# A change to a kernel

A Trainium2 kernel in raw Bass. Each change is traced through the code before it is run; then its result is given, and at the end why.

## The inputs

From the reference program:

~~~python
D_MODEL = 1024
BATCH = 1
SEQ = 256
DEPTH = 2
N_HEADS = 16
HEAD_DIM = D_MODEL // N_HEADS
Q_BLOCK = 128
POOL_WINDOWS = (2, 4, 8, 16)
N_POOL_GROUPS = len(POOL_WINDOWS)
POOL_CH = D_MODEL // N_POOL_GROUPS
N_EXPERTS = 32
N_EXPERT_GROUPS = 4
EXPERTS_PER_GROUP = N_EXPERTS // N_EXPERT_GROUPS
TOPK_GROUPS = 1
TOP_K = 2
D_FF_EXPERT = D_MODEL // 2
EXPERT_BLOCK = 256
N_MIXERS = 2
N_ATTN = (DEPTH + 1) // 2
N_POOL = DEPTH // 2
RMS_EPS = 1e-6
N_EVEN = (DEPTH + 1) // 2
N_ODD = DEPTH // 2
M_WIDTH = D_MODEL // 2
M_HEADS = 4
M_HEAD_DIM = M_WIDTH // M_HEADS
M_CONV = 4
QKV_BLOCK = 4
M_CHUNK = 64
S_WIDTH = D_MODEL // 2
S_GROUP = 16
S_GROUPS = S_WIDTH // S_GROUP
S_STATE = 64
DT_MIN = 1e-3
DT_MAX = 1e-1
IN_EVEN = 2 * M_WIDTH + S_WIDTH
MIX_EVEN = M_WIDTH + S_WIDTH
H_EXPAND = 128
H_HEADS = D_MODEL // H_EXPAND
H_WIDTH = H_HEADS * H_EXPAND
H_CHUNK = 64
IN_ODD = 4 * H_WIDTH
D_FF = -(-8 * D_MODEL // (3 * 256)) * 256
EPS = 1e-6
_drawn_inputs = setup_inputs
def setup_inputs(seed=0):
    out = dict(first_inputs(seed))
    for name, value in second_inputs(seed + 1).items():
        if name != "x":
            out[name + "_2"] = value
    return out
def setup_inputs(seed=0):
    import zlib
    import numpy as np
    out = dict(_drawn_inputs(seed))
    spreads = {}
    factors = {'ab_conv_b_2': 4.808,
     'ab_a_re_2': 200.0,
     'ab_b_glu_2': 27.221,
     'c_lb_raw_2': 7.749,
     'ab_a_im_2': 31.6,
     'ab_log_dt_2': 34.472,
     'ab_b_re_2': 43.696,
     'ab_b_im_2': 43.944,
     'ab_c_re_2': 43.12,
     'ab_c_im_2': 44.504}
    for name, (base, spread) in spreads.items():
        noise = np.random.default_rng([zlib.crc32(name.encode()), seed]).standard_normal(out[name].shape)
        drawn = base * np.exp(spread * noise) if base else spread * noise
        out[name] = __import__('jax').numpy.asarray(drawn.astype(out[name].dtype))
    for name, factor in factors.items():
        out[name] = (out[name] * factor).astype(out[name].dtype)
    return out
~~~

## The kernel

This version passes the check below. Parts that the changes do not touch are left out, as marked.

~~~python
from contextlib import ExitStack
import numpy as np
import concourse.bass as bass
from concourse import mybir
ALU = mybir.AluOpType
ACT = mybir.ActivationFunctionType
F32 = mybir.dt.float32
I32 = mybir.dt.int32
U32 = mybir.dt.uint32
AX = mybir.AxisListType
P = 128
D = 1024
S = 256
TT = S // P
KD = D // P
# ... lines 16 to 29 left out
S_WIDTH, S_GROUPS, S_STATE, S_GROUP = 512, 32, 64, 16
# ... lines 31 to 71 left out
VECTORS = [
    ("ada_b", 96), ("norm_mix_g", 16), ("c", 8), ("c_g_gain_2", 8),
    ("norm_g_2", 64), ("ab_conv_w_2", 16), ("c_lb_raw_2", 16), ("ab_conv_b_2", 4),
# ... lines 75 to 84 left out
class WeightRing:
    def __init__(self, buffer, landed, used):
# ... lines 87 to 93 left out
        self.next = 0
# ... lines 95 to 105 left out
    def take(self, pe, key):
        n = self.next
        self.next += 1
        want, _, k, m = self.units[n]
        assert want == key, (want, key)
        pe.wait_ge(self.landed[self.slots[n]], self.landed_at[n])
        return self.view(n, k, m)
def columns(w, c0, n):
    return w[:, c0:c0 + n].rearrange("(k p) n -> p k n", p=P)
def build_program(nc, A, out):
    with ExitStack() as ctx:
# ... lines 117 to 124 left out
        hT = sb("hT", [P, KD, S])
# ... lines 126 to 131 left out
        ps = ctx.enter_context(nc.psum_tensor("ps", [P, 8, 512], F32))
# ... lines 133 to 146 left out
        def col(name, i, n=1):
            return cols[:, col_at[name] + i:col_at[name] + i + n]
# ... lines 149 to 151 left out
            def take(*shape, dt=F32):
                n = int(np.prod(shape))
                v = arena[:, at[0]:at[0] + n]
                at[0] += n
                assert at[0] <= limit, at
                if dt is not F32:
                    v = v.bitcast(dt)
                names = "abcd"[:len(shape)]
                return v.rearrange(f"p ({' '.join(names)}) -> p {' '.join(names)}",
                                   **dict(zip(names, shape))) if len(shape) > 1 else v
# ... lines 162 to 166 left out
        ring = WeightRing(ring_buffer, weights_landed, weights_used)
        chain = {}
        uses = {"norm": 0, "scaled norm": 0, "turned norm": 0, "normed residual": 0}
# ... lines 170 to 174 left out
        def run_stages(name, eng):
            for n, f in enumerate(programs[name]):
# ... lines 177 to 191 left out
        def keep_busy(pe, count, bank):
            for _ in range(count):
                pe.matmul(ps[:, bank, 0:S], const("upto"), consts[:, 0:S], start=True, stop=True, skip_group_check=True)
# ... lines 195 to 197 left out
        take = carve()
# ... lines 199 to 218 left out
        def start_act(act):
# ... lines 220 to 223 left out
            act.activation(col("c", 0, 8), col("c", 0, 8), ACT.Silu)
# ... lines 225 to 233 left out
        take = carve(TABLES, 17 * 1024)
# ... lines 235 to 237 left out
        take = carve(LOW, TABLES)
        cosT, sinT = take(S_PAIRS, S), take(S_PAIRS, S)
        take = carve(LOW)
        pool_row, pool_w, pool_gain = take(D), take(KD, 256), take(D)
        take = carve(14720)
        router, router_bias = take(KD, N_EXPERTS), take(N_EXPERTS)
        router_loaded = sem("router_loaded")
        def s5_parameters():
# ... lines 246 to 251 left out
            c_in = take(2, 4, S_STATE)
# ... lines 253 to 259 left out
            def s5_loads(pool):
# ... lines 261 to 266 left out
                for n, name in enumerate(("ab_b_re_2", "ab_b_im_2")):
                    pool.dma_start(b_in[:, n, :, :], A[name][0].rearrange("(r g) n p -> (g n) r p", g=2)).then_inc(s5_wide_loaded, 16)
                for n, name in enumerate(("ab_c_re_2", "ab_c_im_2")):
                    pool.dma_start(c_in[:, n, :, :], A[name][0].rearrange("(c g) p n -> (g p) c n", c=4)).then_inc(s5_wide_loaded, 16)
# ... lines 271 to 320 left out
            def s5_second(pool):
# ... lines 322 to 331 left out
                for n in range(2):
# ... lines 333 to 336 left out
                    for g in range(2):
                        ins = pool.tensor_scalar(wide[:, :, g, :], c_in[:, n], const("odd16")[:, g:g + 1], 1.0 - 2.0 * n,
# ... lines 339 to 360 left out
        def s5_tables(pool):
            v = chain["pool"]
            R = S_PAIRS
            half_tmp = hT.rearrange("p k s -> p (k s)").rearrange("p (q s) -> p q s", q=S_PAIRS)
# ... lines 365 to 389 left out
        take = carve()
# ... lines 391 to 393 left out
        def spread(dve):
            v = chain["dve"]
            v(dve.memset(spread_c, 0.0))
            dve.tensor_copy(spread_c[:, :, WIDE - 1], col("c", 0, 8)).then_inc(c_spread, 1)
# ... lines 398 to 425 left out
        def condition_finish(dve, count, layer, n0, n1):
# ... lines 427 to 431 left out
            v(dve.tensor_tensor(by_row(flat)[:, n0:n1, :],
                                ps[:, COND, 0:48].rearrange("p (j n) -> p n j", j=4)[:, 0:n1 - n0, :],
                                by_row(col("ada_b", 48 * layer, 48))[:, n0:n1, :], ALU.add))
# ... lines 435 to 437 left out
            if n0 == 0:
                ins = dve.scalar_tensor_tensor(out=gain[:, layer, 0, :], in0=mod[:, layer, 1, :], scalar=1.0,
                                               in1=col("norm_mix_g", 8 * layer, 8), op0=ALU.add, op1=ALU.mult)
# ... lines 441 to 456 left out
        norm_signals = [sem(f"norm_{n}") for n in ("summed", "meaned", "rooted", "scaled", "turned")]
        x_ready, h_act, h_dve, h_first = sem("x_ready"), sem("h_act"), sem("h_dve"), sem("h_first")
# ... lines 459 to 462 left out
        class norm_steps:
            def __init__(self, scale_cols=None, shift_cols=None, turn=True, by4=False, x_at=None, bank=4, scaled=True):
                self.scale_cols, self.shift_cols, self.by4, self.x_at, self.bank = scale_cols, shift_cols, by4, x_at, bank
                self.u, self.turns = TT * uses["norm"], 4 * uses["turned norm"]
                self.scaled = TT * uses["scaled norm"]
                uses["norm"] += 1
                uses["turned norm"] += turn
# ... lines 470 to 473 left out
            def turned_to(self, k, t):
                on_dve = k in self.BY_DVE
                at = (self.BY_DVE if on_dve else self.BY_ACT).index(k) * P
                return hT[:, k, t * P:(t + 1) * P], ps[:, self.bank + 2 * t + on_dve, at:at + P]
# ... lines 478 to 484 left out
            def act_out(self, act, t):
                act.wait_ge(norm_signals[4], self.turns + 2 * t + 1)
                for k in self.BY_ACT:
                    o, i = self.turned_to(k, t)
                    act.activation(o, i, ACT.Identity, scale=self.scale_cols[:, k:k + 1],
# ... lines 490 to 503 left out
            def dve_out(self, dve, t):
                dve.wait_ge(norm_signals[4], self.turns + 2 * t + 2)
                for k in self.BY_DVE:
                    o, i = self.turned_to(k, t)
                    c = self.scale_cols[:, k:k + 1]
# ... lines 509 to 524 left out
        def first_norm():
# ... lines 526 to 539 left out
            def act_(act):
# ... lines 541 to 547 left out
            def dve_(dve):
# ... lines 549 to 555 left out
            stage(pe_, act_, dve_)
        head_norm_signals = [sem("heads_meaned"), sem("heads_rooted")]
        log_sigmoid_signals = [sem("log_sigmoid_exp"), sem("log_sigmoid_ln")]
        def attention():
# ... lines 560 to 575 left out
            v_tok = take(TT, D)
# ... lines 577 to 591 left out
            def proj_pe(pe):
                for c in range(4):
                    w = ring.take(pe, ("attn_in", c))
                    for j in range(4):
                        n = 4 * c + j
                        bank_free(pe, n)
                        for k in range(KD):
                            ins = pe.matmul(ps[:, n % BANKS, 0:S], w[:, k, j * P:(j + 1) * P], hT[:, k, :],
# ... lines 600 to 605 left out
                for c in range(4, 6):
                    w = ring.take(pe, ("attn_in", c))
                    for t in range(TT):
                        n = 16 + 2 * (c - 4) + t
                        bank_free(pe, n)
                        for k in range(KD):
                            ins = pe.matmul(ps[:, n % BANKS, :], hT[:, k, t * P:(t + 1) * P], w[:, k, :],
# ... lines 613 to 619 left out
                for t in range(TT):
                    for k in range(KD):
                        ins = pe.matmul(ps[:, 20 % BANKS, t * 16:(t + 1) * 16], hT[:, k, t * P:(t + 1) * P], w[:, k, :],
# ... lines 623 to 625 left out
            def take_projection(eng, n, copy):
# ... lines 627 to 629 left out
                else:
                    c, t = divmod(n - 16, 2)
                    copy(v_tok[:, t, c * 512:(c + 1) * 512], ps[:, n % BANKS, :]).then_inc(p_taken, 1)
# ... lines 633 to 685 left out
            turned, copied, mixed, stored = sem("attn_turned"), sem("attn_copied"), sem("attn_mixed"), sem("attn_stored")
# ... lines 687 to 701 left out
            def weigh(pe, i):
# ... lines 703 to 710 left out
                ins.then_inc(turned, 1)
            def mix(pe, i):
# ... lines 713 to 716 left out
                for j in range(2):
                    h = 2 * pair + j
                    for kt in range(qt + 1):
                        m = j * (qt + 1) + kt
                        ins = pe.matmul(ps[64 * j:64 * j + 64, 6, 0:P], v_tok[:, kt, h * 64:(h + 1) * 64],
# ... lines 722 to 726 left out
            def heads_pe(pe):
# ... lines 728 to 740 left out
                for t in range(TT):
                    for c, w in enumerate(units):
# ... lines 743 to 750 left out
            def heads_act(act):
                for i in range(N):
# ... lines 753 to 755 left out
                    if i >= 2:
                        act.wait_ge(turned, i - 1)
# ... lines 758 to 760 left out
            def heads_dve(dve, after):
                v = chain["dve"]
                for i in range(N + 3):
# ... lines 764 to 782 left out
                    if 2 <= i < N + 2:
                        m = i - 2
                        n = 2 * (m // 8 + 1) * P
                        dve.wait_ge(turned, m + 1)
# ... lines 787 to 814 left out
        quad_signals = [sem("quad_" + n) for n in (
            "picked", "weighted", "w_turned", "w_copied", "g_ready", "u_ready", "silu_done", "prod_done", "gathered",
# ... lines 817 to 819 left out
        def experts(layer, lead):
            lead_pe, lead_act, lead_dve, lead_pool, x_at = lead
            norm = norm_steps(gain[:, layer, 1, :], mod[:, layer, 3, :], by4=True, x_at=x_at)
            turns = uses["turned norm"]
# ... lines 824 to 888 left out
            def route_pe(pe):
                pe.wait_ge(router_loaded, 32)
                wait_h(pe, turns)
                for r in range(2):
                    for g in range(4):
                        ins = pe.matmul(ps[32 * g:32 * g + 32, 0, 0:S], router[:, 4 * r + g, :], hT[:, 4 * r + g, :],
# ... lines 895 to 903 left out
                keep_busy(pe, 9 if layer else 2, 0)
# ... lines 905 to 1087 left out
            (picked, weighted, w_turned, w_copied, g_ready, u_ready, silu_done, prod_done, gathered, xa_taken, xb_taken,
# ... lines 1089 to 1116 left out
            def quads_pe(pe):
                pe.drain().then_inc(combined, 1)
                keep_busy(pe, 5, 0)
# ... lines 1120 to 1130 left out
                def up(i, u0, phase, tokens, bank, ready, freed=weights_used, one=None):
# ... lines 1132 to 1141 left out
                    if phase:
                        ins.then_inc(ready, 1)
# ... lines 1144 to 1151 left out
                def down(i, phase, tokens, banks, freed=weights_used, one=None):
                    halves = [w.rearrange("p (k n) -> p k n", k=2) for h in range(2) for w in unit(i, 8 + 2 * phase + h, freed or one or weights_used)]
                    for half, bank in enumerate(banks):
# ... lines 1155 to 1166 left out
                def combine(b, weights, values, opens=False, freed=weights_used):
                    if opens:
                        pe.wait_ge(gates_taken, rows[-1][0])
                    for half in range(2):
                        pe.wait_ge(y_taken, 2 * b + (2 * j0 + 3 + half))
                        for t in range(TT):
                            ins = pe.matmul(ps[:, 2 * half + t, :], weights[:, t, :], values[:, half * 512:(half + 1) * 512],
# ... lines 1174 to 1236 left out
                ring.next += UNITS * FIRST_QUADS
# ... lines 1238 to 1245 left out
            def quads_act(act):
# ... lines 1247 to 1255 left out
                def silu(b, to, bank):
                    act.wait_ge(g_ready, i0 + b + 1)
                    act.activation(to, ps[:, bank, :], ACT.Silu).then_inc(silu_done, 1)
                def quad(i, b, overflow=False):
                    silu(b, silu_g, BG)
                    take_half(b + 1, xgT)
                def wide_quad(b):
                    take_half(b + 1, xgT_b)
                    silu(b, silu_g, BG)
                    silu(b + 1, silu_b, BXA)
                    take_half(b + 2, xgT)
                silu(0, silu_g, BG)
# ... lines 1268 to 1270 left out
                each_quad(act, quad, ((silu_done, 1), (xb_taken, 1)))
            def quads_dve(dve):
# ... lines 1273 to 1278 left out
                def build(count, between=None):
                    for n, a in enumerate((part, part2)):
# ... lines 1281 to 1284 left out
                    for n, a in enumerate((part, part2)):
# ... lines 1286 to 1303 left out
                def multiply(b, gated, bank, to=prod):
                    dve.wait_ge(silu_done, i0 + b + 1)
# ... lines 1306 to 1350 left out
            def all_pe(pe):
                lead_pe(pe)
                norm.pe_turn(pe, 0)
                keep_busy(pe, 6, norm.bank + 2)
                norm.pe_turn(pe, 1)
                keep_busy(pe, 3, 0)
# ... lines 1357 to 1372 left out
            def all_pool(pool):
# ... lines 1374 to 1377 left out
                if layer:
                    pool.wait_ge(combined, j0 + 1 + WIDE_QUAD + 2)
                    pool.dma_start(gates[:, 0, :], A["norm_final_g"].partition_broadcast(P)).then_inc(final_gain_loaded, 16)
                    for n, name in enumerate(("ab_wq_2", "ab_wk_2", "ab_wv_2")):
# ... lines 1382 to 1404 left out
        def pooling():
            norm = norm_steps(turn=False, x_at=new_x())
            scale_cols = gain[:, 1, 0, :]
            x_at = new_x()
            def channel(k):
                return hT[:, k, :], ps[:, 4 + k // 2, (k % 2) * S:(k % 2 + 1) * S], scale_cols[:, k:k + 1]
            def pe_(pe):
                keep_busy(pe, 10, 4)
# ... lines 1413 to 1423 left out
                for t in range(TT):
                    for g in range(4):
                        pe.wait_ge(*((pooled_act, 2 * (g // 2) + 2) if g % 2 else (pooled_dve, 2 * (g // 2) + 2)))
                        for k in range(2):
                            ins = pe.matmul(ps[:, 2 * (g // 2) + t, (g % 2) * 256:(g % 2 + 1) * 256],
                                            hT[:, 2 * g + k, t * P:(t + 1) * P], pool_w[:, 2 * g + k, :],
                                            start=(k == 0), stop=(k == 1))
                    ins.then_inc(pool_y, 1)
            def act_(act):
# ... lines 1433 to 1440 left out
            def dve_(dve, after):
# ... lines 1442 to 1455 left out
            return pe_, act_, dve_, None, x_at
        def final_norm():
            last = norm_steps(turn=False, x_at=new_x(), scaled=False)
            norm = norm_steps(col("norm_g_2", 0, 8), x_at=new_x())
            def pe_(pe):
                keep_busy(pe, 16, norm.bank)
                for t in range(TT):
                    norm.pe_turn(pe, t)
            def act_(act):
                for t in range(TT):
                    last.act_square(act, t)
                for t in range(TT):
                    last.act_root(act, t)
                for t in range(TT):
                    norm.act_square(act, t)
                    norm.act_root(act, t)
                for t in range(TT):
                    norm.act_out(act, t)
            def dve_(dve):
                add_from_psum(dve)
                dve.wait_ge(final_gain_loaded, 16)
                for t in range(TT):
                    last.dve_root(dve, t)
                    dve.scalar_tensor_tensor(out=x[:, t, :], in0=x[:, t, :], scalar=last.column(3, t), in1=gates[:, 0, :],
                                             op0=ALU.mult, op1=ALU.mult).then_inc(x_ready, 1)
                norm.dve_scale(dve, 0)
                norm.dve_scale(dve, 1)
                for t in range(TT):
                    norm.dve_out(dve, t)
            stage(pe_, act_, dve_)
        residual_signals = [sem(f"residual_{n}") for n in (
# ... lines 1487 to 1493 stand in the diff
            base = 4 * n
            ssq, ms, rt, rstd = small[:, 52:56], small[:, 56:58], small[:, 58:60], small[:, 60:62]
            u = TT * n
            if scale_cols is not None:
                turns = uses["turned norm"]
                uses["turned norm"] += 1
            halves = [slice(512 * half, 512 * half + 512) for half in range(2)]
            each = 1 if scale_cols is None else 2
# ... lines 1502 to 1509 stand in the diff
                    ins = act.activation(xn[:, t, halves[half]], ps[:, 2 * half + t, :], ACT.Square,
                                         accum_out=ssq[:, 2 * half + t:2 * half + t + 1])
                ins.then_inc(summed, 1)
                act.wait_ge(meaned, at(t))
                act.activation(rt[:, t:t + 1], ms[:, t:t + 1], ACT.Sqrt).then_inc(rooted, 1)
                if scale_cols is None:
                    return
                act.wait_ge(x_ready, x_at + t)
                act.activation(xn[:, t, :], x[:, t, :], ACT.Square, accum_out=ssq[:, t:t + 1]).then_inc(summed, 1)
# ... lines 1519 to 1525 stand in the diff
                v = chain["dve"]
                dve.wait_ge(summed, at(t))
                m, r = ms[:, t:t + 1], rstd[:, t:t + 1]
                v(dve.tensor_tensor(m, ssq[:, t:t + 1], ssq[:, 2 + t:3 + t], ALU.add))
                dve.tensor_scalar(m, m, 1.0 / D, EPS, ALU.mult, ALU.add).then_inc(meaned, 1)
                dve.wait_ge(rooted, at(t))
                v(dve.reciprocal(r, rt[:, t:t + 1]))
                if t == 0:
                    dve.wait_ge(gain_loaded, 16 * (n + 1))
                for half in range(2):
                    ins = dve.scalar_tensor_tensor(out=xn[:, t, halves[half]], in0=ps[:, 2 * half + t, :], scalar=r,
                                                   in1=row_gain[:, halves[half]], op0=ALU.mult, op1=ALU.mult)
                v(ins)
                dve.tensor_tensor(x[:, t, :], x[:, t, :], xn[:, t, :], ALU.add).then_inc(x_ready, 1)
                if scale_cols is None:
                    return
                dve.wait_ge(summed, at(t) + 1)
                dve.tensor_scalar(m, ssq[:, t:t + 1], 1.0 / D, EPS, ALU.mult, ALU.add).then_inc(meaned, 1)
                dve.wait_ge(rooted, at(t) + 1)
# ... lines 1545 to 1551 stand in the diff
                if scale_cols is None:
# ... lines 1553 to 1564 stand in the diff
                    act_tile(act, t)
            def dve_(dve):
# ... lines 1567 to 1574 stand in the diff
                    for c, w in enumerate(units):
                        for k in range(KD):
                            ins = pe.matmul(ps[:, 2 * c + t, :], fT[:, k, t * P:(t + 1) * P], w[:, k, :],
                                            start=(k == 0), stop=(k == KD - 1))
                        ins.then_inc(block_ready, 1)
                        if t == TT - 1:
                            release(pe)
                for t in range(TT):
                    pe_tile(pe, t)
# ... lines 1584 to 1590 stand in the diff
            rows = [(r, min(4, FT - r)) for r in range(0, FT, 4)]
            n0 = len(ring.units)
            for c, n in chunks:
                ring.add(("w1", c), columns(w1, c, n), KD, n)
                ring.add(("w3", c), columns(w3, c, n), KD, n)
            for r, n in rows:
                ring.add(("w2", r), w2[r * P:(r + n) * P, :].rearrange("(k p) n -> p k n", p=P), n, D)
            stream.append(stream_units(n0, len(ring.units)))
            take = carve(0, 17 * 1024)
# ... lines 1600 to 1606 stand in the diff
                for c, n in chunks:
                    a = ring.take(pe, ("w1", c))
                    b = ring.take(pe, ("w3", c))
# ... lines 1610 to 1619 stand in the diff
                pe.wait_ge(act_ready, f0 + FT)
                def down(w, r, k, t):
                    for half in range(2):
                        ins = pe.matmul(ps[:, 2 * half + t, :], aT[:, r + k, t * P:(t + 1) * P],
                                        w[:, k, 512 * half:512 * half + 512], start=(r + k == 0), stop=(r + k == FT - 1))
                        if r + k == FT - 1:
                            ins.then_inc(block_ready, 1)
                for r, n in rows[:-2]:
                    w = ring.take(pe, ("w2", r))
                    for k in range(n):
                        for t in range(TT):
                            down(w, r, k, t)
                    release(pe)
                units = [(r, n, ring.take(pe, ("w2", r))) for r, n in rows[-2:]]
                for t in range(TT):
                    for r, n, w in units:
                        for k in range(n):
                            down(w, r, k, t)
                        if t == TT - 1:
                            release(pe)
                for t in range(TT):
                    pe_tile(pe, t)
            def act_(act):
                load_gain(act, 2 * layer + 1, A["norm_g_2"][layer, 3])
                for f in range(FT):
# ... lines 1645 to 1656 stand in the diff
            n0 = len(ring.units)
            for at, c in enumerate((2, 0, 1)):
                ring.add(("ab_in", c), columns(A["ab_w_in_2"][0], 512 * c, 512), KD, 512, slot=(4 + at) % RING)
            ring.add(("glu",), A["ab_w_glu_2"][0].rearrange("(k p) n -> p k n", p=P), 4, 512, slot=1)
            for c in range(2):
                ring.add(("ab_out", c), columns(A["ab_w_out_2"][0], 512 * c, 512), KD, 512, slot=4 + c)
            stream.append(stream_units(n0, len(ring.units)))
            scratch = ring_buffer[:, 2:4, :].rearrange("p r n -> p (r n)")
            take = carve(0, LOW)
            usT = take(4, S)
            PAD = M_CONV - 1
            xm = take(4, PAD + S + 1)
            szT = take(4, S)
            xcT = take(4, S)
            conv = take(4, S)
            v_ext = take(TT, M_HEADS, M_DIM + 1)
            t1, t2, t3, b_tok, a_tok, m_tok = (take(TT, 4) for _ in range(6))
            stats, mean_var = take(TT, 4, 6), take(TT, 4, 2)
            sd, rstd, shift = take(TT, 4), take(TT, 4), take(4)
            qkvT = scratch[:, 0:3072].rearrange("p (n s) -> p n s", n=12)
            spread = scratch[:, 3072:4608].rearrange("p (a b c) -> p a b c", a=3, b=4)
            h_tok = scratch[:, 4608:5632].rearrange("p (a b c) -> p a b c", a=TT, b=M_HEADS)
            a_rows, m_rows = scratch[:, 5632:5888], scratch[:, 5888:6144]
            z = scratch[:, 6144:8192].rearrange("p (a q s) -> p a q s", a=2, q=4)
            t_re, t_im = xn[:, 0, :].rearrange("p (q s) -> p q s", q=4), gates[:, 0, :].rearrange("p (q s) -> p q s", q=4)
            yT = xn[:, 1, :].rearrange("p (k s) -> p k s", k=4)
            mixT = hT
            W = 3 * P
            flat_h = hT.rearrange("p k s -> p (k s)")
# ... lines 1686 to 1706 left out
            def all_pe(pe):
# ... lines 1708 to 1713 left out
                def project(w, j, n, ks=range(KD)):
                    o = open_tile(n) if ks[0] == 0 else bank(n)
                    for k in ks:
                        ins = pe.matmul(o[:, 0:S], w[:, k, j * P:(j + 1) * P], hT[:, k, :], start=(k == 0), stop=(k == KD - 1))
# ... lines 1718 to 1728 left out
                def outputs(c):
# ... lines 1730 to 1732 left out
                    for i, (n, part) in enumerate(((0, z[:, 0]), (1, z[:, 1]), (1, t_re), (0, t_im))):
# ... lines 1734 to 1825 left out
                keep_busy(pe, 4, 6)
                for h in range(4):
                    if h < 3:
                        scores(h + 1)
                    else:
                        pe.wait_ge(num_taken, 2)
                        keep_busy(pe, 9, NUM[1])
# ... lines 1833 to 1835 left out
                keep_busy(pe, 3, GLU[0])
# ... lines 1837 to 1848 left out
                keep_busy(pe, 4, 6)
            def all_act(act):
# ... lines 1851 to 1853 left out
                load_gain(act, 0, A["norm_g_2"][0, 1])
# ... lines 1855 to 1858 left out
                take_tile(Z0, szT[:, 0, :], bank(Z0)[:, 0:S], ACT.Silu)
                act.wait_ge(conv_ready, 1)
                act.activation(xcT, conv, ACT.Silu).then_inc(conv_done, 1)
# ... lines 1862 to 1866 left out
                for h in range(4):
                    ins = act.activation(conv[:, h, :], xcT[:, h, :], ACT.Identity, scale=col("ab_skip_2", h))
# ... lines 1869 to 1874 left out
                for j in range(1, 4):
                    take_tile(Z + j, szT[:, j, :], bank(Z + j)[:, 0:S], ACT.Silu)
# ... lines 1877 to 1903 left out
                for n in range(4):
                    act.wait_ge(glu_ready, n + 1)
                    act.activation(mixT[:, 4 + n, :], ps[:, GLU[n], 0:S], ACT.Sigmoid, bias=col("ab_b_glu_2", n)).then_inc(sig_ready, 1)
            def all_dve(dve):
# ... lines 1908 to 1937 left out
                def take_y(c):
                    dve.wait_ge(y_ready, c + 1)
                    dve.scalar_tensor_tensor(out=yT[:, c, :], in0=usT[:, c, :], scalar=col("ab_d_2", c),
                                             in1=ps[:, Y, 0:S], op0=ALU.mult, op1=ALU.add).then_inc(y_taken, 1)
                def convolve(n):
                    dve.wait_ge(tile_taken, XM + n + 1)
                    v(dve.tensor_scalar(conv[:, n, :], xm[:, n, 0:S], col("ab_conv_w_2", n), col("ab_conv_b_2", n),
                                        ALU.mult, ALU.add))
                    for j in range(1, M_CONV):
                        ins = dve.scalar_tensor_tensor(out=conv[:, n, :], in0=xm[:, n, j:j + S], scalar=col("ab_conv_w_2", 4 * j + n),
# ... lines 1948 to 2009 left out
                def mlstm_out():
                    dve.wait_ge(skipped, 1)
                    for h in range(4):
                        dve.wait_ge(hnT_ready, h // 2 + 1)
                        v(dve.scalar_tensor_tensor(out=conv[:, h, :], in0=ps[:, 4 + h // 2, (h % 2) * S:(h % 2 + 1) * S],
                                                   scalar=col("ab_mh_gain_2", h), in1=conv[:, h, :], op0=ALU.mult, op1=ALU.add))
                        dve.tensor_tensor(mixT[:, h, :], conv[:, h, :], szT[:, h, :], ALU.mult)
                def glu_out(n):
                    dve.wait_ge(sig_ready, n + 1)
                    dve.tensor_tensor(mixT[:, 4 + n, :], yT[:, n, :], mixT[:, 4 + n, :], ALU.mult)
# ... lines 2020 to 2058 left out
                        floor()
                turned_in(3)
                weigh(0)
                scans(3, range(2))
                weigh(1)
                finish(0)
                scans(3, range(2, 4))
                weigh(2)
                finish(1)
                turn_out(3)
                weigh(3)
                finish(2)
                for h in range(2):
                    statistics(h)
                finish(3)
                take_y(3)
                for h in range(2, 4):
                    statistics(h)
                variances()
                normed()
                for n in range(3):
                    glu_out(n)
                mlstm_out()
                glu_out(3)
# ... lines 2083 to 2089 stand in the diff
            for c in UNIT_ORDER:
                ring.add(("c_in", c), columns(A["c_w_in_2"][0], 512 * c, 512), KD, 512)
            for c in range(2):
                ring.add(("c_out", c), columns(A["c_w_out_2"][0], 512 * c, 512), KD, 512)
            stream.append(stream_units(n0, len(ring.units)))
            take = carve(0, 17 * 1024)
            qT, kT, v_tok, gT, b = (take(8, S), take(8, S), take(TT, D), take(8, S), take(8, S))
            e_in, e_state, e_intra = (take(8, S) for _ in range(3))
            lb, lb1, p0, p1, pm = (take(8) for _ in range(5))
            b_last, decay = take(8, 4), take(8, 4)
            restart = take(S)
            ready, taken_a, taken_d, lb_in, lb_exp = (sem("c_" + n) for n in ("proj_ready", "taken_act", "taken_dve", "lb_in", "lb_exp"))
            tiles = [("f", n) for n in range(8)] + [("q", n) for n in range(8)] + \
                    [("i", n) for n in range(4)] + [("g", n) for n in range(8)]
            by_act = [n for n, (kind, _) in enumerate(tiles) if kind != "i"]
            by_dve = [n for n, (kind, _) in enumerate(tiles) if kind == "i"]
            def wait_bank(pe, n):
                if n >= 8:
                    m = n - 8
                    if m in by_act:
                        pe.wait_ge(taken_a, by_act.index(m) + 1)
                    else:
                        pe.wait_ge(taken_d, by_dve.index(m) + 1)
            def proj_pe(pe):
                n = 0
                for c in UNIT_ORDER:
                    w = ring.take(pe, ("c_in", c))
                    if c in (4, 5):
# ... lines 2118 to 2138 stand in the diff
                act.activation(p0, p0, ACT.Exp)
                act.activation(p1, p1, ACT.Exp).then_inc(lb_exp, 1)
                def evict(n):
# ... lines 2142 to 2148 stand in the diff
                for half in range(2):
                    hs = slice(4 * half, 4 * half + 4)
                    act.activation(e_in[:, hs, :], b[:, hs, :], ACT.Ln).then_inc(log_ready, 1)
                act.wait_ge(b_ready, 1)
                act.activation(e_in, b, ACT.Exp)
                act.activation(decay, b_last, ACT.Exp).then_inc(e_ready, 1)
                act.wait_ge(d_ready, 1)
                act.activation(e_state, b, ACT.Exp, scale=-1.0).then_inc(e_ready, 1)
                act.activation(e_intra, b, ACT.Exp).then_inc(e_ready, 1)
                for n in by_act[16:]:
                    evict(n)
            log_ready, b_ready, e_ready, d_ready, decayed = (
                sem("c_" + n) for n in ("log_ready", "b_ready", "e_ready", "d_ready", "decayed"))
            chunks = "p h (c s) -> p h c s"
            def proj_dve(dve):
                v = chain["dve"]
                v(dve.memset(restart, 1.0))
                v(dve.memset(restart.rearrange("p (c s) -> p c s", c=4)[:, :, 0:1], 0.0))
                r0, r1 = col("c_lb_raw_2", 0, 8), col("c_lb_raw_2", 8, 8)
                v(dve.tensor_tensor(pm, r0, r1, ALU.max))
                v(dve.tensor_tensor(p0, r0, pm, ALU.subtract))
                dve.tensor_tensor(p1, r1, pm, ALU.subtract).then_inc(lb_in, 1)
                dve.wait_ge(lb_exp, 1)
                v(dve.tensor_tensor(pm, p0, p1, ALU.add))
                v(dve.reciprocal(pm, pm))
                v(dve.tensor_tensor(p0, p0, pm, ALU.mult))
                v(dve.tensor_tensor(p1, p1, pm, ALU.mult))
                v(dve.tensor_tensor(lb, p0, p1, ALU.add))
                v(dve.tensor_tensor(lb, lb, p0, ALU.subtract))
                v(dve.tensor_scalar(lb1, lb, -1.0, 1.0, ALU.mult, ALU.add))
                for h in range(8):
                    dve.wait_ge(taken_a, h + 1)
                    ins = dve.tensor_scalar(b[:, h, :], kT[:, h, :], lb1[:, h:h + 1], lb[:, h:h + 1], ALU.mult, ALU.add)
                v(ins)
                dve.tensor_scalar(kT, b, -1.0, 1.0, ALU.mult, ALU.add).then_inc(decayed, 1)
                for h in range(8):
                    if h % 4 == 0:
                        dve.wait_ge(log_ready, h // 4 + 1)
                    ins = dve.tensor_tensor_scan(b[:, h, :], restart, e_in[:, h, :], 0.0, ALU.mult, ALU.add)
                v(ins)
                wide = b.rearrange(chunks, c=4)
                dve.tensor_copy(b_last, wide[:, :, :, H_CHUNK - 1]).then_inc(b_ready, 1)
                def take_v(n):
# ... lines 2192 to 2198 stand in the diff
                for h in range(8):
                    ins = dve.tensor_tensor(wide[:, h], wide[:, h], b_last[:, h, :].unsqueeze(2).to_broadcast([P, 4, H_CHUNK]),
                                            ALU.subtract)
                ins.then_inc(d_ready, 1)
                dve.tensor_tensor(e_in, e_in, qT, ALU.mult)
                for n in by_dve[2:]:
                    take_v(n)
                dve.wait_ge(e_ready, 2)
                dve.tensor_tensor(e_state, e_state, kT, ALU.mult)
                dve.wait_ge(e_ready, 3)
                v(dve.tensor_tensor(e_intra, e_intra, qT, ALU.mult))
                dve.memset(b, 0.0)
                dve.wait_ge(taken_a, 24)
                for h in range(8):
                    dve.tensor_scalar(gT[:, h, :], gT[:, h, :], col("c_g_gain_2", h), None, ALU.mult)
            stage(proj_pe, proj_act, proj_dve)
            flat = b.rearrange("p h s -> p (h s)")
            sc = flat[:, 0:512].rearrange("p (b t c) -> p b t c", b=2, t=TT)
            state = flat[:, 512:512 + 768].rearrange("p (b n c) -> p b n c", b=2, n=3)
            k_tok = flat[:, 1280:1280 + 512].rearrange("p (b t c) -> p b t c", b=2, t=TT)
            ssq = small[:, 0:16].rearrange("p (t h) -> p t h", t=TT)
            mask = const("bits_chunk").bitcast(U32)
            k_ready, k_taken, s_ready, s_taken, u_ready, states, o_ready, o_summed, o_taken = (
                sem("c_" + n) for n in ("k_ready", "k_taken", "s_ready", "s_taken", "u_ready", "states", "o_ready", "o_summed",
                                        "o_taken"))
            def heads_pe(pe):
# ... lines 2225 to 2235 left out
                def update(h):
# ... lines 2237 to 2240 left out
                    for c, (bank, at) in enumerate(((4, 0), (5, 0), (4, P))):
                        rows = slice(64 * (c % 2), 64 * (c % 2) + 64)
                        ins = pe.matmul(ps[:, bank, at:at + P], k_tok[rows, h % 2, c // 2, :], v_tok[rows, c // 2, head],
                                        start=True, stop=True)
                    ins.then_inc(u_ready, 1)
                def output(h):
# ... lines 2247 to 2251 left out
                    for t in range(TT):
                        o = ps[:, 6 + h % 2, t * P:(t + 1) * P]
                        pe.matmul(o, sc[:, h % 2, t, :], v_tok[:, t, head], start=True, stop=False, skip_group_check=True)
# ... lines 2255 to 2263 left out
                keep_busy(pe, 2, 7)
# ... lines 2265 to 2318 left out
            ms_ready, rt_ready = head_norm_signals
            o_scaled, oT_ready = sem("c_o_scaled"), sem("c_oT_ready")
            def out_dve(dve):
                v = chain["dve"]
                dve.tensor_scalar(ms, ssq, 1.0 / P, EPS, ALU.mult, ALU.add).then_inc(ms_ready, 1)
                dve.wait_ge(rt_ready, 2)
                v(dve.reciprocal(rstd, ms))
                for t in range(TT):
                    o = xn[:, t, :].rearrange("p (h c) -> p h c", h=8)
                    dve.tensor_tensor(o, o, rstd[:, t, :].unsqueeze(2).to_broadcast([P, 8, P]), ALU.mult).then_inc(o_scaled, 1)
                for bank in range(4):
                    dve.wait_ge(oT_ready, bank + 1)
                    dve.tensor_tensor(hT[:, 2 * bank:2 * bank + 2, :], ps[:, bank, :].rearrange("p (k s) -> p k s", k=2),
                                      gT[:, 2 * bank:2 * bank + 2, :], ALU.mult)
            def out_act(act):
                act.wait_ge(ms_ready, 2)
                act.activation(ms, ms, ACT.Sqrt).then_inc(rt_ready, 1)
            def out_pe(pe):
                keep_busy(pe, 9, 0)
                pe.wait_ge(o_scaled, 2)
                for k in range(KD):
                    for t in range(TT):
                        ins = pe.transpose(ps[:, k // 2, (k % 2) * S + t * P:(k % 2) * S + (t + 1) * P],
                                           xn[:, t, k * P:(k + 1) * P], ident)
# ... lines 2343 to 2349 stand in the diff
                lead = attention()
            elif name == "moe0":
                experts(0, lead)
            elif name == "layer1":
                lead = pooling()
            elif name == "moe1":
                experts(1, lead)
            elif name == "final":
                final_norm()
# ... lines 2359 to 2365 stand in the diff
                feed_forward(1, None)
        out_written = sem("out_written")
        n_stages = len(programs["pe"])
        block = ctx.enter_context(nc.Block())
        @block.sync
        def _(sp):
            for step in stream:
                step(sp)
            for t in range(TT):
                sp.wait_ge(x_ready, uses["x"] - TT + t + 1)
                sp.dma_start(out[0, t * P:(t + 1) * P, :], x[:, t, :]).then_inc(out_written, 16)
            sp.wait_ge(out_written, 16 * TT)
            sp.wait_ge(stage_done, 4 * n_stages)
        @block.tensor
        def _(pe):
            run_stages("pe", pe)
        @block.scalar
        def _(act):
            run_stages("act", act)
        @block.vector
        def _(dve):
            chain["dve"] = Chain(dve, dve_step)
            run_stages("dve", dve)
        @block.gpsimd
# ... lines 2390 to 2393 left out
INPUTS = [
    "x", "c", "norm_mix_g", "norm_ffn_g", "ada_w", "ada_b", "attn_w_in", "attn_f_bias", "attn_w_o", "pool_w",
    "pool_scale", "router_w", "router_bias", "exp_w1", "exp_w3", "exp_w2", "norm_final_g", "norm_g_2",
# ... lines 2397 to 2416 left out
~~~

## The check

Each version is built for the chip and then run in the instruction-level simulator with its race detector on. The run must end, and the outputs must be finite and agree with the reference within bounds. A version can fail by a data race, a semaphore race, a deadlock, NaN or inf, wrong values, a read of memory that it has not written, or a refusal by the build. The simulator fills memory that was never written with NaN and refuses most reads of bytes that still belong to an earlier tile. The race detector takes semaphore waits and drains, with what follows from them, as order. Queue order serves between TensorE's matmuls and transposes, except in the row-tile case below; on another engine it does not order a compute instruction's write after an earlier compute instruction's read, whatever the distance. It also counts as data races, when nothing orders them, two engines on one PSUM bank and 32-partition quadrant, reads included; two matmuls from different row tiles of one tiling mode into one bank and quadrant; and two Pool instructions in which different Q7 cores both read or both write the same 16 partitions, the cores being counted from each operand's start partition. A wait on an engine's compute instruction covers its earlier compute instructions. Most reads of SBUF or PSUM bytes last written under another tensor's name are refused, padding included.

## Change 1, to the kernel above

~~~diff
--- before.py
+++ after.py
@@ -1487,7 +1487,7 @@
             "gain_loaded", "summed", "meaned", "rooted", "scaled", "turned")]
         def load_gain(act, n, gain_row):
             act.dma_start(gates[:, (n + 1) % 2, :], gain_row.partition_broadcast(P)).then_inc(residual_signals[0], 16)
-        def residual_norm(ready, n, scale_cols):
+        def residual_norm(ready, n, scale_cols, ahead=None):
             gain_loaded, summed, meaned, rooted, scaled, turned = residual_signals
             x_at = new_x()
             row_gain = gates[:, (n + 1) % 2, :]
@@ -1502,8 +1502,8 @@
             def at(t):
                 return 2 * u + each * t + 1
             def turned_to(k, t):
-                o = (k % 2) * S + t * P
-                return hT[:, k, t * P:(t + 1) * P], ps[:, 4 + k // 2, o:o + P]
+                bank, o = (4 + k // 2, (k % 2) * S) if t == 0 else (4 + k // 2 % 2, (k % 2 + 2 * (k // 4)) * P)
+                return hT[:, k, t * P:(t + 1) * P], ps[:, bank, o:o + P]
             def act_tile(act, t):
                 act.wait_ge(ready, base + 2 * t + 2)
                 for half in range(2):
@@ -1519,7 +1519,7 @@
                 act.wait_ge(meaned, at(t) + 1)
                 act.activation(rt[:, t:t + 1], ms[:, t:t + 1], ACT.Sqrt).then_inc(rooted, 1)
                 for k in (2, 3, 6, 7):
-                    act.wait_ge(turned, 2 * (u + t) + k // 4 + 1)
+                    act.wait_ge(turned, 2 * (u + t) + (1 if t else k // 4 + 1))
                     o, i = turned_to(k, t)
                     act.activation(o, i, ACT.Identity, scale=scale_cols[:, k:k + 1]).then_inc(h_act if t else h_first, 1)
             def dve_tile(dve, t):
@@ -1545,7 +1545,7 @@
                 v(dve.reciprocal(r, rt[:, t:t + 1]))
                 dve.tensor_scalar(xn[:, t, :], x[:, t, :], r, None, ALU.mult).then_inc(scaled, 1)
                 for k in (0, 1, 4, 5):
-                    dve.wait_ge(turned, 2 * (u + t) + k // 4 + 1)
+                    dve.wait_ge(turned, 2 * (u + t) + (2 if t else k // 4 + 1))
                     o, i = turned_to(k, t)
                     dve.tensor_scalar(o, i, scale_cols[:, k:k + 1], None, ALU.mult).then_inc(h_dve if t else h_first, 1)
             def pe_tile(pe, t):
@@ -1553,12 +1553,12 @@
                     return
                 if t:
                     pe.wait_ge(h_first, 8 * (turns + 1))
-                    keep_busy(pe, 14, 4)
+                    ahead(pe)
                 pe.wait_ge(scaled, u + t + 1)
-                for k in range(KD):
+                for i, k in enumerate((2, 3, 6, 7, 0, 1, 4, 5) if t else range(KD)):
                     _, o = turned_to(k, t)
                     ins = pe.transpose(o, xn[:, t, k * P:(k + 1) * P], ident)
-                    if k % 4 == 3:
+                    if i % 4 == 3:
                         ins.then_inc(turned, 1)
             def act_(act):
                 for t in range(TT):
@@ -1567,8 +1567,8 @@
                 for t in range(TT):
                     dve_tile(dve, t)
             return pe_tile, act_, dve_
-        def project_out(tag, fT, n, scale_cols):
-            pe_tile, act_, dve_ = residual_norm(block_ready, n, scale_cols)
+        def project_out(tag, fT, n, scale_cols, ahead):
+            pe_tile, act_, dve_ = residual_norm(block_ready, n, scale_cols, ahead)
             def pe_(pe):
                 units = [ring.take(pe, (tag, c)) for c in range(2)]
                 for t in range(TT):
@@ -1584,7 +1584,24 @@
             stage(pe_, act_, dve_)
         block_ready = sem("block_ready")
         ffn_signals = [sem(f"ffn_{n}") for n in ("up_ready", "silu_done", "act_ready")]
-        def feed_forward(layer, scale_cols):
+        NEXT_BANKS = (0, 2, 6, 7, 1, 3, 4, 5)
+        F_AHEAD, C_AHEAD = 2, 4
+        def up_ahead(pe):
+            weights = [ring.take(pe, (name, 0)) for name in ("w1", "w3")]
+            ring.next -= 2
+            for f in range(F_AHEAD):
+                for i, w in enumerate(weights):
+                    for k in range(KD):
+                        pe.matmul(ps[:, NEXT_BANKS[f], i * S:i * S + P], w[:, k, f * P:(f + 1) * P], hT[:, k, 0:P],
+                                  start=(k == 0), stop=(k == KD - 1))
+        def c_ahead(pe):
+            w = ring.take(pe, ("c_in", 2))
+            ring.next -= 1
+            for j in range(C_AHEAD):
+                for k in range(KD):
+                    pe.matmul(ps[:, NEXT_BANKS[j], 0:P], w[:, k, j * P:(j + 1) * P], hT[:, k, 0:P],
+                              start=(k == 0), stop=(k == KD - 1))
+        def feed_forward(layer, scale_cols, ahead=None):
             w1, w3, w2 = A["ffn_w1_2"][layer], A["ffn_w3_2"][layer], A["ffn_w2_2"][layer]
             FT = F_FF // P
             chunks = [(c, min(512, F_FF - c)) for c in range(0, F_FF, 512)]
@@ -1600,7 +1617,7 @@
             aT = take(FT, S)
             silu = take(2, S)
             up_ready, silu_done, act_ready = ffn_signals
-            pe_tile, act_after, dve_after = residual_norm(block_ready, 2 * layer + 1, scale_cols)
+            pe_tile, act_after, dve_after = residual_norm(block_ready, 2 * layer + 1, scale_cols, ahead)
             f0 = FT * layer
             def pe_(pe):
                 f = 0
@@ -1610,10 +1627,11 @@
                     for j in range(n // P):
                         if f >= 8:
                             pe.wait_ge(act_ready, f0 + f - 7)
+                        s0 = P if f < F_AHEAD else 0
                         for i, w in enumerate((a, b)):
                             for k in range(KD):
-                                ins = pe.matmul(ps[:, f % 8, i * S:(i + 1) * S], w[:, k, j * P:(j + 1) * P], hT[:, k, :],
-                                                start=(k == 0), stop=(k == KD - 1))
+                                ins = pe.matmul(ps[:, NEXT_BANKS[f % 8], i * S + s0:(i + 1) * S], w[:, k, j * P:(j + 1) * P],
+                                                hT[:, k, s0:S], start=(k == 0), stop=(k == KD - 1))
                         ins.then_inc(up_ready, 1)
                         f += 1
                     pe.drain().then_inc(weights_used, 2)
@@ -1645,12 +1663,12 @@
                     act.wait_ge(up_ready, f0 + f + 1)
                     if f >= 2:
                         act.wait_ge(act_ready, f0 + f - 1)
-                    act.activation(silu[:, f % 2, :], ps[:, f % 8, 0:S], ACT.Silu).then_inc(silu_done, 1)
+                    act.activation(silu[:, f % 2, :], ps[:, NEXT_BANKS[f % 8], 0:S], ACT.Silu).then_inc(silu_done, 1)
                 act_after(act)
             def dve_(dve):
                 for f in range(FT):
                     dve.wait_ge(silu_done, f0 + f + 1)
-                    dve.tensor_tensor(aT[:, f, :], silu[:, f % 2, :], ps[:, f % 8, S:2 * S], ALU.mult).then_inc(act_ready, 1)
+                    dve.tensor_tensor(aT[:, f, :], silu[:, f % 2, :], ps[:, NEXT_BANKS[f % 8], S:2 * S], ALU.mult).then_inc(act_ready, 1)
                 dve_after(dve)
             stage(pe_, act_, dve_)
         def mixer_ab():
@@ -2083,7 +2101,7 @@
             stage(all_pe, all_act, all_dve)
             scratch_used = 4 * len(programs["pe"])
             stream.append(lambda sp: sp.wait_ge(stage_done, scratch_used))
-            project_out("ab_out", mixT, 0, col("norm_g_2", 16, 8))
+            project_out("ab_out", mixT, 0, col("norm_g_2", 16, 8), up_ahead)
         def mixer_c():
             n0 = len(ring.units)
             UNIT_ORDER = (2, 3, 0, 1, 4, 5, 6, 7)
@@ -2118,21 +2136,22 @@
                         for t in range(TT):
                             wait_bank(pe, n)
                             for k in range(KD):
-                                ins = pe.matmul(ps[:, n % 8, :], hT[:, k, t * P:(t + 1) * P], w[:, k, :],
+                                ins = pe.matmul(ps[:, NEXT_BANKS[n % 8], :], hT[:, k, t * P:(t + 1) * P], w[:, k, :],
                                                 start=(k == 0), stop=(k == KD - 1))
                             ins.then_inc(ready, 1)
                             n += 1
                     else:
                         for j in range(4):
                             wait_bank(pe, n)
+                            s0 = P if n < C_AHEAD else 0
                             for k in range(KD):
-                                ins = pe.matmul(ps[:, n % 8, 0:S], w[:, k, j * P:(j + 1) * P], hT[:, k, :],
+                                ins = pe.matmul(ps[:, NEXT_BANKS[n % 8], s0:S], w[:, k, j * P:(j + 1) * P], hT[:, k, s0:S],
                                                 start=(k == 0), stop=(k == KD - 1))
                             ins.then_inc(ready, 1)
                             n += 1
                     release(pe)
                 wait_bank(pe, n)
-                keep_busy(pe, 4, n % 8)
+                keep_busy(pe, 4, NEXT_BANKS[n % 8])
             def proj_act(act):
                 load_gain(act, 2, A["norm_g_2"][1, 1])
                 act.wait_ge(lb_in, 1)
@@ -2142,7 +2161,7 @@
                     kind, i = tiles[n]
                     act.wait_ge(ready, n + 1)
                     o, f = {"q": (qT, ACT.Silu), "f": (kT, ACT.Sigmoid), "g": (gT, ACT.Silu)}[kind]
-                    act.activation(o[:, i, :], ps[:, n % 8, 0:S], f).then_inc(taken_a, 1)
+                    act.activation(o[:, i, :], ps[:, NEXT_BANKS[n % 8], 0:S], f).then_inc(taken_a, 1)
                 for n in by_act[:16]:
                     evict(n)
                 act.wait_ge(decayed, 1)
@@ -2192,7 +2211,7 @@
                     _, i = tiles[n]
                     dve.wait_ge(ready, n + 1)
                     c, t = divmod(i, 2)
-                    dve.tensor_copy(v_tok[:, t, c * 512:(c + 1) * 512], ps[:, n % 8, :]).then_inc(taken_d, 1)
+                    dve.tensor_copy(v_tok[:, t, c * 512:(c + 1) * 512], ps[:, NEXT_BANKS[n % 8], :]).then_inc(taken_d, 1)
                 for n in by_dve[:2]:
                     take_v(n)
                 dve.wait_ge(e_ready, 1)
@@ -2343,7 +2362,7 @@
                     if k % 2:
                         ins.then_inc(oT_ready, 1)
             stage(out_pe, out_act, out_dve)
-            project_out("c_out", hT, 2, col("norm_g_2", 48, 8))
+            project_out("c_out", hT, 2, col("norm_g_2", 48, 8), up_ahead)
         for name in STAGES:
             if name == "layer0":
                 first_norm()
@@ -2359,7 +2378,7 @@
             elif name == "mixer_ab":
                 mixer_ab()
             elif name == "ffn0":
-                feed_forward(0, col("norm_g_2", 32, 8))
+                feed_forward(0, col("norm_g_2", 32, 8), c_ahead)
             elif name == "mixer_c":
                 mixer_c()
             elif name == "ffn1":
~~~

### Trace

1. Hunks.
- `residual_norm` and `project_out` gain `ahead`.
- `turned_to`: tile 0 goes to bank `4 + k // 2` at `(k % 2) * S`; tile 1 is packed into banks 4 and 5.
- ACT and DVE waits on `turned` for t=1 become +1 and +2.
- `pe_tile`: `keep_busy(pe, 14, 4)` is replaced by `ahead(pe)`; transpose order for t=1 is 2,3,6,7,0,1,4,5.
- New `NEXT_BANKS`, `up_ahead` (banks 0, 2; `w1`, `w3`), `c_ahead` (banks 0, 2, 6, 7; `c_in` 2).
- `feed_forward` and `mixer_c` projections: banks through `NEXT_BANKS`, token 0:128 skipped for the first 2 or 4 tiles; their readers are remapped.
- Call sites pass `up_ahead` or `c_ahead`; `ffn1` has `scale_cols` None and returns before `ahead`.

2. Layout for t=1. `k // 2 % 2` parses as `(k//2)%2`. k=0,1: bank 4, offsets 0, 128. k=2,3: bank 5, 0, 128. k=4,5: bank 4, 256, 384. k=6,7: bank 5, 256, 384. All end within 512 columns. ACT (2,3,6,7) reads bank 5 only, DVE (0,1,4,5) bank 4 only. For t=0 the banks and offsets equal the old formula at t=0.

3. `turned` counts. Tile 0 gives 2u+1, 2u+2. For t=1, i=3 (k=7, last bank-5 write) gives 2u+3, i=7 gives 2u+4. ACT waits `2 * (u + 1) + 1` = 2u+3: bank 5 is complete, and PE then writes only bank 4. DVE waits 2u+4: everything is written. Do tile-1 transposes overwrite tile-0 data still being read? `pe.wait_ge(h_first, 8 * (turns + 1))` covers all eight tile-0 evacuations, four from each engine, before any of them. Two increments per tile remain, so later totals are unchanged.

4. `ahead` reads `hT[:, k, 0:P]`, written by those eight evacuations; the same `h_first` wait precedes it. ACT and DVE later write `hT[:, k, P:2P]`, disjoint bytes.

5. Do `ahead` writes collide with readers of banks 0 and 2? The residual lives in `ps[:, 2 * half + t, :]`: tile 0 in banks 0, 2; tile 1 in banks 1, 3. ACT's Square of banks 0, 2 increments `summed` and precedes its `h_first` increments; DVE's `scalar_tensor_tensor` on them precedes its own. A wait on a compute instruction covers the engine's earlier compute instructions, so `h_first` closes both. During `ahead`, ACT and DVE work on banks 1, 3. `c_ahead` also writes banks 6, 7, whose tile-0 readers (k=4..7) are counted in `h_first`; tile 1 no longer uses them. Hence no bank is shared.

6. Do later `start=True` matmuls destroy the early results? The Trainium skill, "PSUM — Partial Sum Buffer", states that a first matmul clears the written-bits of the bank, not the data. In `up_ahead`, f=0: group i=0 fills columns 0:128 through k=7, then i=1 fills 256:384. Next stage, f=0: `i * S + s0:(i + 1) * S` gives 128:256, then 384:512, against `hT[:, k, 128:256]`, 128 wide on both sides. Each group closes before the next opens in that bank, and matmuls complete in program order ("TensorE: Matmul & The Clock Gate" in the Trainium skill). All 512 columns are written when `up_ready` fires. For `mixer_c`, n=0..3: 0:128 early, 128:256 late, reader takes `0:S`. The data survive.

7. Does anything overwrite banks 0, 2, 6, 7 between? After `ahead` the PE stage holds only transposes into 4, 5. In the next stage f=2,3 go to banks 6, 7, f=4,5 to 1, 3, f=6,7 to 4, 5. f=8 returns to bank 0 behind `act_ready >= f0 + 1`, which follows DVE's read and, through `silu_done`, ACT's; f=21 waits f0+14, the reader of f=13, same index 5. `NEXT_BANKS` is a permutation, so the reuse distance stays 8; `wait_bank` with `m = n - 8` holds likewise, and the final `keep_busy` at n=28 uses bank 1 after the wait on tile 20. The opening lines of those `pe_` functions and `run_stages` are left out, so what orders the first tiles against the previous stage is not visible.

8. Weights identity. `c_ahead` takes `("c_in", 2)`, first in `UNIT_ORDER`, columns `j * P`, matching n=0..3. `up_ahead` takes chunk c=0, columns `f * P`, matching j=f. `take` asserts `want == key` on `self.units[n]`. Are the units registered by then? `stage` stores functions in `programs`, and `run_stages` runs them inside the block after the `STAGES` loop, so all `ring.add` calls are done. `ring.next` after `project_out`'s two takes points at the next stage's first unit; `ring.next -= 2` restores it, and the repeated wait on `landed_at[n]` is already met.

9. Can those weights land before the stage ends? PE now waits for them mid-stage, so their DMA must not depend on later events.
- Slots free by `weights_used`, from `release(pe)`; in `project_out` both releases come in the t=1 matmul loop, in `feed_forward` every `w2` release precedes `pe_tile`. All earlier units are thus released before `ahead`.
- After `mixer_ab`, SP runs `sp.wait_ge(stage_done, scratch_used)`, with `scratch_used` taken before `project_out` adds its stage. It waits for the end of the mixer stage only, which precedes `up_ahead`. That same wait keeps `w1`, `w3` off the scratch slots 2:4 until the scratch is dead.
- `ab_out` sits in slots 4, 5; `w1` and `w3` either take other slots or wait on those releases.
The slot arithmetic in `add` and `stream_units` is left out; the printed lines show no cycle.

10. Release accounting. `ahead` adds no increment of `weights_used`. The slot is freed by the next stage's `pe.drain().then_inc(weights_used, 2)` or `release(pe)`, after the early matmuls, so refill cannot overtake them.

11. The removed `keep_busy` carried no wait or increment. It passed `skip_group_check=True` because it rewrote bank 4; each new group is a plain start-to-stop run of eight matmuls on one output with no other group open in the bank. Operands are fp32 SBUF and PSUM slices of 128 by 128, legal for PE.

12. Weighing. Banks, `turned` values, accumulation groups and ring indices all agree. The riskiest new access is `ahead` writing banks 0, 2, 6, 7 while tile 1 is in flight, closed by `pe.wait_ge(h_first, 8 * (turns + 1))` with tile 1 confined to banks 1, 3, 4, 5. Residual doubt lies in a deadlock on early weights or a race at the stage opening, in lines left out. The forecast is a pass.

Verdict before the run: it passes the check (chance of passing: 77 in 100).

### Result

The version passed the check. It also gave the right result on a Trainium2 chip.

## Why change 1 passed

A near version failed with a data race:

~~~text
PsumBankConflict: PSUM bank conflict (core 0): DVE READ(ps) and the earlier PE WRITE(ps) both use PSUM bank 4, partitions 0-31, and nothing orders them: the earlier instruction is PE instruction #3501 and engine DVE is only synchronized with PE instructions through #3499.
Prior Instruction I-5016 :  PE Matmult out=[dt.float32@ps_set+2432:[[4096, 128], [1, 128]]] in=[dt.float32@consts_set:[[2288, 128], [1, 128]], dt.float32@xn_set+1664:[[2048, 128], [1, 128]]] start_tensor_calc=True stop_tensor_calc=True is_transpose=True tile_size=(128, 128) tile_position=(0, 0) 
[cut]
~~~

From that version to this one:

~~~diff
--- before.py
+++ after.py
@@ -1520,5 +1520,5 @@
                 act.activation(rt[:, t:t + 1], ms[:, t:t + 1], ACT.Sqrt).then_inc(rooted, 1)
                 for k in (2, 3, 6, 7):
-                    act.wait_ge(turned, 2 * (u + t) + k // 4 + 1)
+                    act.wait_ge(turned, 2 * (u + t) + (1 if t else k // 4 + 1))
                     o, i = turned_to(k, t)
                     act.activation(o, i, ACT.Identity, scale=scale_cols[:, k:k + 1]).then_inc(h_act if t else h_first, 1)
@@ -1546,5 +1546,5 @@
                 dve.tensor_scalar(xn[:, t, :], x[:, t, :], r, None, ALU.mult).then_inc(scaled, 1)
                 for k in (0, 1, 4, 5):
-                    dve.wait_ge(turned, 2 * (u + t) + k // 4 + 1)
+                    dve.wait_ge(turned, 2 * (u + t) + (2 if t else k // 4 + 1))
                     o, i = turned_to(k, t)
                     dve.tensor_scalar(o, i, scale_cols[:, k:k + 1], None, ALU.mult).then_inc(h_dve if t else h_first, 1)
@@ -1556,8 +1556,8 @@
                     ahead(pe)
                 pe.wait_ge(scaled, u + t + 1)
-                for k in range(KD):
+                for i, k in enumerate((2, 3, 6, 7, 0, 1, 4, 5) if t else range(KD)):
                     _, o = turned_to(k, t)
                     ins = pe.transpose(o, xn[:, t, k * P:(k + 1) * P], ident)
-                    if k % 4 == 3:
+                    if i % 4 == 3:
                         ins.then_inc(turned, 1)
             def act_(act):
~~~

The tightest place is the new packing of tile 1 in `turned_to`: k=0,1,4,5 share bank 4 and k=2,3,6,7 share bank 5. The rule, from the check and from the Trainium skill, "PSUM — Partial Sum Buffer": two engines on one bank and quadrant collide even at different columns, so a reader must wait for the last write to that bank and quadrant that does not itself wait for the reader.

The near version kept `range(KD)` and `k // 4 + 1`. DVE's wait for k=0 was met after the transpose of k=3, while k=4 and k=5 still wrote bank 4. The message names a DVE read of bank 4 against one of those writes: offset 2432 = 4 × 512 + 384 is k=5 of tile 1, as is `xn_set+1664` = 1024 + 5 × 128. #3499, two before #3501, is likely k=3, which carries the increment.

This version orders the transposes `(2, 3, 6, 7, 0, 1, 4, 5)`. ACT waits for 2u+3, after k=7, the last transpose into bank 5; DVE's `(2 if t else k // 4 + 1)` waits for 2u+4, after k=5. The old waits were safe in the original kernel because `4 + k // 2` put k=0..3 in banks 4, 5 and k=4..7 in banks 6, 7; tile 0 keeps that layout.

The trace in hindsight. Steps 2 and 3 decided it: one bank per engine for tile 1, and waits of 2u+3 and 2u+4 falling after the last transpose into banks 5 and 4. That is the place where the near version broke; step 12 ranked the `ahead` writes above it. One sentence of step 7 is false: the opening lines of `pe_` in `feed_forward` and of `proj_pe` are printed and hold no wait on the previous stage; what is left out is the body of `run_stages`. Step 11's reason for `skip_group_check=True` is unsupported, since `keep_busy` passes that flag for every bank. Step 7 (order at the stage opening) and step 9 (slot arithmetic in `add` and `stream_units`) rested on left-out lines and said so; step 8 inferred that `stage` only stores functions. The pass settles these: no assert on `want == key`, no deadlock on the early weights, no race reported at the stage opening.

To carry over. When a change repacks PSUM outputs into fewer banks, list every PE write per bank and check that each reader's wait falls after the last write to its bank that does not itself wait for the reader, not only after the write of its own columns.
